# A change to a kernel

A Trainium2 kernel in raw Bass. Each change is traced through the code before it is run; then its result is given, and at the end why.

## The inputs

From the reference program:

~~~python
D_MODEL = 1024
BATCH = 1
SEQ = 512
DEPTH = 1
D_MIX = D_MODEL
D_A = D_MIX // 2
D_B = D_MIX - D_A
HEAD_DIM = 64
N_GROUPS_A = D_A // HEAD_DIM
N_GROUPS_B = D_B // HEAD_DIM
K_SHORT = 3
K_CONFORMER = 31
K_FFN = 3
D_FF = 2816
D_IN = 3 * D_A + 2 * D_B
RMS_EPS = 1e-6
LN_EPS = 1e-5
DEPTH_2 = 2
CHUNK = 64
N_MIXERS = 2
RET_HEADS = 4
RET_DK = D_MODEL // RET_HEADS
RET_DV = 2 * RET_DK
RET_QK = RET_HEADS * RET_DK
RET_VW = RET_HEADS * RET_DV
ROPE_BASE = 10000.0
ATT_HEADS = 16
ATT_DH = D_MODEL // ATT_HEADS
PAST_CHUNKS = 8
BAND_PAST = PAST_CHUNKS * CHUNK
BAND = (PAST_CHUNKS + 1) * CHUNK
MAX_REL = 256
REL_TABLE = MAX_REL + CHUNK
D_FF_2 = 4 * D_MODEL
EPS = 1e-6
_drawn_inputs = setup_inputs
def setup_inputs(seed=0):
    out = dict(first_inputs(seed))
    for name, value in second_inputs(seed + 1).items():
        if name != "x":
            out[name + "_2"] = value
    return out
def setup_inputs(seed=0):
    import zlib
    import numpy as np
    out = dict(_drawn_inputs(seed))
    spreads = {}
    factors = {'ln_b_b': 4.739,
     'ret_gn_g_2': 13.802,
     'att_rel_bias_2': 64.0,
     'mlp_norm_g_2': 4.615,
     'att_w_in_2': 3.485,
     'att_w_out_2': 3.43}
    for name, (base, spread) in spreads.items():
        noise = np.random.default_rng([zlib.crc32(name.encode()), seed]).standard_normal(out[name].shape)
        drawn = base * np.exp(spread * noise) if base else spread * noise
        out[name] = __import__('jax').numpy.asarray(drawn.astype(out[name].dtype))
    for name, factor in factors.items():
        out[name] = (out[name] * factor).astype(out[name].dtype)
    return out
~~~

## The kernel

This version passes the check below. Parts that the changes do not touch are left out, as marked.

~~~python
from contextlib import ExitStack
import concourse.bass as bass
from concourse import mybir
import numpy as np
F32 = mybir.dt.float32
F32R = mybir.dt.float32r
ALU = mybir.AluOpType
ACT = mybir.ActivationFunctionType
P = 128
SEQ = 512
D = 1024
KT = D // P
ST = SEQ // P
HALF = 128
FF = 2816
D_A = 512
TAPS = 31
PADC = TAPS // 2
UPW = SEQ + 2 * PADC
RET_HEADS = 4
ATT_HEADS = 16
MLP_CHUNKS = 4
# ... lines 23 to 27 left out
MASKED = -3.0e38
MIX_UNITS = 20
ROWS = {}
# ... lines 31 to 40 left out
FIRST_TAP = [0, 0, TENSOR_TAPS + POOL_TAPS, TENSOR_TAPS + POOL_TAPS]
MIX_IN_BLOCKS = MIX_UNITS // 2
# ... lines 43 to 49 left out
CONV_BANK = [5, 4, 5, 4]
# ... lines 51 to 54 left out
BY_KEY = [0, 640, 1024, 512]
BY_QUERY = [0, 1024, 128, 512]
PACKED = 1280
TURNED = ((4, 0, 512), (5, 512, 512), (6, 1024, 256))
# ... lines 59 to 64 stand in the diff
class Count:
    def __init__(self):
        self.n, self.turn, self.per = 0, None, 0
    def value(self, off=0):
        return self.n + off if self.turn is None else self.turn * self.per + (self.n + off)
    def beyond(self, k):
        return self.turn is not None or self.n > k
# ... lines 72 to 75 left out
        self.block, self.unit = Count(), Count()
        self.latest = None
    def made(self, sem, k=1):
        self.of[sem].n += k
        self.latest = sem
        return k
    def next(self, sem, k=1):
        self.of[sem].n += k
        return self.of[sem].value()
    def now(self, sem):
        return self.of[sem].value()
    def own(self):
        return self.latest, self.of[self.latest].value()
    def repeat(self, turns, body):
        every = [*self.of.values(), self.block, self.unit]
        before = [x.n for x in every]
        body(0)
        per = [x.n - b for x, b in zip(every, before)]
        if turns == 1:
            return
        with self.engine.Fori(1, turns) as i:
            for x, b, p in zip(every, before, per):
                x.n, x.per, x.turn = b, p, i
            body(i)
        for x, b, p in zip(every, before, per):
            assert x.n - b == p
            x.n, x.turn = b + turns * p, None
def build(nc, phases, x_in, w_in, w_out, w_gate, w_up, w_down, ret_w_in, ret_w_out, att_w_in,
# ... lines 104 to 107 left out
    with ctx:
        def sb(name, shape, dt=F32):
            return ctx.enter_context(nc.sbuf_tensor(name, shape, dt))
# ... lines 111 to 113 left out
        hh = sb("hid_hi", [P, KT, SEQ], F32R)
        hl = sb("hid_lo", [P, KT, SEQ], F32R)
        raw = sb("raw", [P, 2, 2048])
        wh = sb("w_hi", [P, 2, 2048], F32R)
# ... lines 118 to 123 stand in the diff
        kh, kl = k_parts[:, 0:2, :], k_parts[:, 2:4, :]
        av = sb("att_v", [P, ST, 512], F32R)
        pth = sb("probs_t_hi", [P, PACKED], F32R)
        ptl = sb("probs_t_lo", [P, PACKED], F32R)
        r_bc = sb("r_bc", [P, SEQ])
# ... lines 129 to 133 left out
        cols = sb("cols", [P, 64])
        with ExitStack() as early:
            work = early.enter_context(nc.sbuf_tensor("work", [P, 8448], F32))
            tap_w = early.enter_context(nc.sbuf_tensor("tap_w", [P, 4, 2, P], F32))
        sb("work_in_attention", [P, 7176])
        ko = sb("k_odd", [P, 4, SEQ], F32R)
        ps = ctx.enter_context(nc.psum_tensor("ps", [P, 8, SEQ], F32))
# ... lines 141 to 143 left out
        ms, root, rc, t4 = (cols[:, 4 * k:4 * k + 4] for k in range(4))
# ... lines 145 to 148 left out
        def part(at, *shape):
            n = int(np.prod(shape))
            v = work[:, at:at + n]
            return v if len(shape) == 1 else v.rearrange("p (a b) -> p a b", a=shape[0])
# ... lines 153 to 162 left out
        gpad, gconv, gact, hval = part(3072, 2, SEQ + 2), part(4100, 2, SEQ), part(5124, 2, SEQ), part(6148, 2, SEQ)
        cos, sin, decay = part(0, SEQ), part(512, SEQ), part(1024, RET_HEADS, SEQ)
        sg, o_sb, ptf = part(3072, 4, SEQ), part(5120, ST, SEQ), part(7168, PACKED)
# ... lines 166 to 171 stand in the diff
        def prow(name, r):
            at, n = ROWS[name]
            assert r < n if isinstance(r, int) else True
            if isinstance(r, int):
                return prm[:, at + r:at + r + 1]
            return prm[:, bass.ds(r + at, 1)]
        sems = []
        def sem(name):
            sems.append(ctx.enter_context(nc.semaphore(name)))
# ... lines 181 to 186 stand in the diff
        unit_taken = sem("unit_taken")
        x_added = sem("x_added")
        x_ready = sem("x_ready")
        hid_ready = sem("hid_ready")
        hi_made = sem("hi_made")
        curve_made = sem("curve_made")
        to_hi = sem("to_hi")
# ... lines 194 to 204 left out
        dve_step = sem("dve_step")
# ... lines 206 to 235 left out
        mix_ready = sem("mix_ready")
        turned_before_att = 4 * RET_HEADS if "ret" in phases else 0
# ... lines 238 to 244 stand in the diff
                return ("final", "final_norm_g_2", 0)
            return {"ffn": ("norm", "norm_ffn_g", 0), "ret": ("double", "mix_norm_g_2", 0),
                    "mlp0": ("norm", "mlp_norm_g_2", 0), "att": ("norm", "mix_norm_g_2", 8),
                    "mlp1": ("norm", "mlp_norm_g_2", 8)}[phases[k]]
        @block.sync
        def _(sp):
# ... lines 251 to 258 stand in the diff
                src = matrix.rearrange("(k p) f -> p k f", p=P)[:, rows, wide]
                sp.dma_start(dst, src).then_inc(w_landed[slot], c.made(w_landed[slot], 16))
                c.block.n += 1
# ... lines 262 to 264 left out
            def outs_k8(matrix, k0, nk=KT):
                for b in range(4):
                    load(matrix, k0, nk, 256 * b, 256)
            for f in phases:
# ... lines 269 to 281 left out
                    def chunk(i, tiles=8):
                        for b in range(tiles // 2):
                            load(w_gate, 0, KT, i * 1024 + 256 * b, 256)
                            load(w_up, 0, KT, i * 1024 + 256 * b, 256)
                        outs_k8(w_down, i * 8, tiles)
                    c.repeat(2, chunk)
                    chunk(2, 6)
                if f == "ret":
                    def head(h):
# ... lines 291 to 294 left out
                        for c0 in (4096, 4352):
                            load(ret_w_in, 0, KT, h * 512 + c0, 256)
# ... lines 297 to 319 stand in the diff
            sp.wait_ge(out_stored, 16 * KT)
        @block.gpsimd
        def _(pool):
            c = Counts(pool, sems)
            nc.gpsimd.memset(ones[:, :], 1.0).then_inc(ones_set, 1)
            def low_half(slot, half, signal=w_lo, tiles=slice(None)):
                cut = (slice(None), slot, tiles, slice(HALF * half, HALF * (half + 1)))
                view = [t[:, :, :].rearrange("p s (k c) -> p s k c", c=256)[cut] for t in (wl, raw, wh)]
                nc.gpsimd.tensor_tensor(view[0], view[1], view[2].bitcast(F32), ALU.subtract).then_inc(signal, c.made(signal))
# ... lines 329 to 343 left out
            def short_filter(t):
# ... lines 345 to 352 left out
                nc.gpsimd.tensor_tensor(y, y, r_bc[:, :], ALU.mult).then_inc(short_ready, c.made(short_ready))
            for signal, tiles in ((first_lo, slice(0, KT // 2)), (w_lo, slice(KT // 2, KT))):
                for half in range(2):
                    if signal is first_lo:
                        pool.wait_ge(w_hi, c.next(w_hi))
                    low_half(0, half, signal, tiles)
            for u in range(2, MIX_UNITS):
                next_half(u // 2 % 2, u % 2)
                if u in PARTS_BEHIND:
# ... lines 362 to 368 stand in the diff
        @block.tensor
        def _(pe):
            c = Counts(pe, sems)
            banks = [4]
            def product(o, a, b, first, last):
# ... lines 374 to 385 stand in the diff
                w = weights(slot, 256)
                for k in range(nk):
                    if between and k == nk // 2:
                        between()
                    a = [t[:, k, HALF * half:HALF * (half + 1)] for t in w]
                    mm = product(ps[:, c.unit.n % banks[0], :], a, [t[:, k, :] for t in rhs], k == 0, k == nk - 1)
                mm.then_inc(unit_done, c.made(unit_done))
# ... lines 393 to 399 stand in the diff
                    if ready and m == 0:
                        pe.wait_ge(ready, c.next(ready))
                    if last and (m, k) == (0, 3):
                        pe.wait_ge(*last)
                    f = half + 2 * m
                    a = [t[:, k, P * f:P * (f + 1)] for t in w]
                    bank = (2 * half if bank0 is None else bank0) + m
                    mm = product(ps[:, bank, :], a, [t[:, k0 + k, :] for t in rhs], k == 0, k == 3)
                mm.then_inc(unit_done, c.made(unit_done))
# ... lines 409 to 415 stand in the diff
                    s = 2 * half + m
                    for k in range(KT):
                        a = [t[:, k, P * s:P * (s + 1)] for t in lhs]
                        mm = product(ps[:, c.unit.n % banks[0], 256 * m:256 * (m + 1)], a, [t[:, k, :] for t in w],
                                     k == 0, k == KT - 1)
                mm.then_inc(unit_done, c.made(unit_done))
# ... lines 422 to 428 stand in the diff
                for s in (2 * half, 2 * half + 1):
                    for k in range(4):
                        a = [t[:, n // 2 * 4 + k, P * s:P * (s + 1)] for t in X]
                        mm = product(ps[:, s, :], a, [t[:, k, :] for t in w], n < 2 and k == 0, n >= 2 and k == 3)
                mm.then_inc(unit_done, c.made(unit_done))
# ... lines 434 to 469 left out
            X, H = (xh, xl), (hh, hl)
            def unit_pair(rhs, nk=KT, order=None, ready=None, fresh=False, across=False, between=None, early=None):
                order = order or list(range(nk))
                late = nk // 2
                for part in (order[:-late], order[-late:]):
                    for n in range(2):
                        if between and n and part[0] != order[0]:
                            between()
                        first = part[0] == order[0]
                        if first:
# ... lines 480 to 491 stand in the diff
                            if n == 0:
                                pe.wait_ge(ready, c.next(ready))
                            a = [t[:, k, HALF * half:HALF * (half + 1)] for t in w]
                            mm = product(ps[:, (c.unit.n + n) % banks[0], :], a, [t[:, k, :] for t in rhs],
                                         k == order[0], k == order[-1])
                        if not first:
                            mm.then_inc(unit_done, c.made(unit_done))
# ... lines 499 to 512 left out
            for f in phases:
# ... lines 514 to 545 left out
                    def chunk(i, tiles=8, first=False):
                        if first:
                            first_units(order, plain=True)
                        for _ in range(4 if first else 0, 2 * tiles):
                            unit8(X)
                        unit_pair(H, tiles, ready=hid_ready)
                        for _ in range(6):
                            unit8(H, tiles)
# ... lines 554 to 557 left out
                if f == "ret":
                    def head(h, first=False):
# ... lines 560 to 591 left out
                        for j in range(4):
                            for i in range(ST):
                                mm = nc.tensor.transpose(ps[:, 4 + j, P * i:P * (i + 1)],
                                                         o_sb[:, i, P * j:P * (j + 1)], ident[:, :])
                            mm.then_inc(turned, c.made(turned))
                        unit8(X)
                        unit4(H, 0, ready=hid_ready, fresh=2)
                        for _ in range(3):
                            unit4(H, 0)
                    head(0, True)
# ... lines 602 to 618 stand in the diff
                        slot0 = (c.unit.n - n) // 2 % 2
                        unit8(X, slot=(slot0 + n % 2) % 2, half=n // 2, ahead=(1, 2, 0, 1)[n], between=between)
                    def unit4_narrow(n):
# ... lines 622 to 718 left out
        def _(act):
# ... lines 720 to 727 left out
            def convert(n=1):
                for _ in range(n):
                    place = c.of[w_hi]
                    halves = place.n
# ... lines 732 to 741 stand in the diff
                convert()
            def make_root():
                act.wait_ge(to_curve, c.next(to_curve))
                nc.scalar.activation(root, ms, ACT.Sqrt).then_inc(curve_made, c.made(curve_made))
            def make_roots():
                act.wait_ge(to_curve, c.next(to_curve))
                nc.scalar.activation(ps[:, 5, :], ps[:, 4, :], ACT.Sqrt).then_inc(curve_made, c.made(curve_made))
# ... lines 749 to 761 stand in the diff
                if kind == "final":
                    nc.scalar.activation(x[:, d, :], x[:, d, :], ACT.Copy, scale=prow(name, row + d)).then_inc(hi_made, c.made(hi_made))
                    return
                nc.scalar.activation(x[:, d, :], x[:, d, :], ACT.Copy, scale=prow("norm_final_g", d)).then_inc(act_step, c.made(act_step))
                act.wait_ge(act_step, c.now(act_step))
                nc.scalar.activation(xh[:, d, :], x[:, d, :], ACT.Copy, scale=prow(name, row + d)).then_inc(hi_made, c.made(hi_made))
                nc.scalar.activation(square_bank(place, 1), x[:, d, :], ACT.Square).then_inc(curve_made, c.made(curve_made))
            def out_units8(prepare=None):
                for d in range(KT):
                    if d < KT - 1:
                        after_unit()
                    if prepare:
                        act.wait_ge(unit_taken, c.unit.value(0 if d < KT - 1 else 1))
                        prep(d, d, *prepare)
                after_unit()
# ... lines 777 to 801 left out
            def load_bias(h):
                for p0, n in ((0, 448), (64, SEQ)):
                    act.dma_start(bias[p0:p0 + 64, h % 4, 0:n], bias_dram[h, p0:p0 + 64, 0:n]).then_inc(bias_landed[h % 4], 16)
# ... lines 805 to 821 left out
            for f in phases:
# ... lines 823 to 895 left out
                if f == "ret":
# ... lines 897 to 938 left out
                    head(0)
                    head(1)
# ... lines 941 to 957 stand in the diff
                    chunk(MLP_CHUNKS - 1, nxt)
                if f == "att":
                    banks[0] = 2
                    make_root()
                    def qk_done(n):
                        act.wait_ge(unit_done, c.next(unit_done))
                        c.unit.n += 1
                        convert((1, 0, 2, 1)[n])
                    def qk_hi(n, later=0):
                        act.wait_ge(unit_taken, c.unit.value(-later))
# ... lines 968 to 1076 left out
        def _(dve):
# ... lines 1078 to 1080 left out
            def bank():
                return ps[:, c.unit.n % banks[0], :]
# ... lines 1083 to 1128 left out
            def factor():
                spread_factor()
                V.tensor_copy(r_bc[:, :], ps[:, 5, :]).then_inc(dve_step, c.made(dve_step))
                dve.wait_ge(dve_step, c.now(dve_step))
            def input_lo(d, name, row):
                dve.wait_ge(hi_made, c.next(hi_made))
                V.scalar_tensor_tensor(xl[:, d, :], x[:, d, :], prow(name, row + d), xh[:, d, :].bitcast(F32),
                                       ALU.mult, ALU.subtract).then_inc(x_ready, c.made(x_ready))
            def start_sums(prepare):
# ... lines 1138 to 1148 stand in the diff
                    add_squares(r_bc, 1, stats_in if last else dve_step)
                else:
                    add_squares(ssq, 0, stats_in if last else dve_step)
# ... lines 1152 to 1171 stand in the diff
                    V.tensor_tensor(x[:, d, :], x[:, d, :], bank(), ALU.add).then_inc(unit_taken, c.made(unit_taken))
                    if prepare:
                        finish_tile(NATURAL, d, prepare)
                    c.unit.n += 1
            def out_units4(prepare=None, between=None):
                for n, d in enumerate(K4_ORDER):
                    half, m = n // 2 % 2, n % 2
                    if m == 0:
                        dve.wait_ge(unit_done, c.next(unit_done))
# ... lines 1181 to 1196 left out
            def hid_lo(k, src):
                dve.wait_ge(hi_made, c.next(hi_made))
                V.tensor_tensor(hl[:, k, :], src, hh[:, k, :].bitcast(F32), ALU.subtract).then_inc(hid_ready, c.made(hid_ready))
# ... lines 1200 to 1218 left out
            for f in phases:
# ... lines 1220 to 1354 left out
                if f == "ret":
# ... lines 1356 to 1461 left out
                    def v_unit(n):
                        dve.wait_ge(unit_done, c.next(unit_done))
                        dve.wait_ge(hi_made, c.next(hi_made))
                        for s in (2 * n - 4, 2 * n - 3):
                            i = V.scalar_tensor_tensor(hl[:, 4 + s, :], ps[:, s, :], rc[:, s:s + 1], hh[:, 4 + s, :].bitcast(F32),
                                                       ALU.mult, ALU.subtract)
                            if s % 2:
                                i.then_inc(unit_taken, c.made(unit_taken, 3 if n == 2 else 1))
# ... lines 1470 to 1472 left out
                    head(0, first=True)
                    head(1)
# ... lines 1475 to 1497 stand in the diff
                    factor()
                    def value_lo():
                        dve.wait_ge(unit_done, c.next(unit_done))
                        dve.wait_ge(hi_made, c.next(hi_made))
                        half = c.unit.n % 2
# ... lines 1503 to 1630 left out
    half = D // RET_HEADS // 2
# ... lines 1632 to 1640 left out
def program(nc, a, phases=PHASES):
# ... lines 1642 to 1665 left out
~~~

## The check

Each version is built for the chip and then run in the instruction-level simulator with its race detector on. The run must end, and the outputs must be finite and agree with the reference within bounds. A version can fail by a data race, a semaphore race, a deadlock, NaN or inf, wrong values, a read of memory that it has not written, or a refusal by the build. The simulator fills memory that was never written with NaN and refuses most reads of bytes that still belong to an earlier tile.

## Change 1, to the kernel above

~~~diff
--- before.py
+++ after.py
@@ -59,6 +59,12 @@
 SCORES = {0: (2, 0), 2: (2, 128), 3: (3, 0), 1: (6, 256)}
 K4_ORDER = [0, 2, 1, 3, 4, 6, 5, 7]
 NATURAL = list(range(KT))
+QUARTERS = ("b11", "b21", "t1", "b22", "t2", "t3", "t4")
+BLOCK_KINDS = {"mix": ["raw"] * 14, "ffn": ["raw"] * 34, "ret": ["raw"] * 32, "att": ["raw"] * 16,
+               "mlp0": (["raw"] * 4 + list(QUARTERS)) * MLP_CHUNKS, "mlp1": (["raw"] * 4 + list(QUARTERS)) * MLP_CHUNKS}
+ADDED_TO = {"b11": (0, 0), "b21": (0, 0), "t1": (1, 1), "b22": (0, 1), "t2": (0, 1), "t3": (1, 1), "t4": (1, 0)}
+IN_A = ("b11", "t2", "t3", "t4")
+LAST_TILES = [4, 6, 5, 7, 0, 2, 1, 3]
 def taps_after(u):
     g = u - FIRST_TAP_UNIT
     return range(g, min(g + 1, TENSOR_TAPS)) if g >= 0 else range(0)
@@ -118,6 +124,9 @@
         wl = sb("w_lo", [P, 2, 2048], F32R)
         with ExitStack() as early:
             pieces = early.enter_context(nc.sbuf_tensor("filter_pieces", [P, 17 * SEQ], F32))
+        with ExitStack() as early:
+            combined = early.enter_context(nc.sbuf_tensor("combined", [P, 6144], F32R))
+            down_0 = early.enter_context(nc.sbuf_tensor("down_0", [P, 2048], F32))
         qh = sb("q_hi", [P, 2, SEQ], F32R)
         ql = sb("q_lo", [P, 2, SEQ], F32R)
         k_parts = sb("k_parts", [P, 4, SEQ], F32R)
@@ -166,6 +175,24 @@
         final_square = part(5124, SEQ)
         def square_bank(place, which):
             return ps[:, 4 + 2 * (place % 2) + which, :]
+        down = [down_0[:, :], part(2048, 2048), part(4096, 2048), part(0, 2048)]
+        down_of = {"b11": down[0], "b22": down[2], "b21": down[3], "t1": down[0], "t3": down[1]}
+        even_sq, a12_sq = part(7172, SEQ), part(7684, 256)
+        combined_hi, combined_lo = (combined[:, at:at + 3072].rearrange("p (n k c) -> p n k c", n=3, k=4) for at in (0, 3072))
+        in_psum = ps[:, 4:8, :]
+        def operand(kind, k):
+            if kind in ("b21", "t4"):
+                cut = slice(0, 256) if kind == "b21" else slice(256, 512)
+                return hh[:, k, cut], hl[:, k, cut]
+            if kind in ("t1", "t2"):
+                cut = slice(0, 256) if kind == "t1" else slice(256, 512)
+                return hh[:, 4 + k, cut], hl[:, 4 + k, cut]
+            n = ("b11", "t3", "b22").index(kind)
+            return combined_hi[:, n, k, :], combined_lo[:, n, k, :]
+        def halves_of(block, half):
+            return block.rearrange("p (k c) -> p k c", c=256)[:, :, HALF * half:HALF * (half + 1)]
+        def psum_half(half):
+            return in_psum.rearrange("p b (k c) -> p (b k) c", c=256)[:, :, HALF * half:HALF * (half + 1)]
         bias, probs, mixed = part(0, 4, SEQ), part(2048, 2, PACKED), [part(4608, SEQ), part(5124, SEQ)]
         def av_part(s, which):
             return av[:, s, :].rearrange("p (h c d) -> p h c d", h=4, c=2)[:, :, which, :]
@@ -181,6 +208,21 @@
             return sems[-1]
         w_landed = [sem(f"w_landed{i}") for i in range(2)]
         bias_landed = [sem(f"bias_landed{i}") for i in range(4)]
+        down_landed = [sem(f"down_landed{i}") for i in range(4)]
+        t1_made = sem("t1_made")
+        t1_copied = sem("t1_copied")
+        t2_made = sem("t2_made")
+        t3_made = sem("t3_made")
+        t_lo = sem("t_lo")
+        even_made = sem("even_made")
+        s3_made = sem("s3_made")
+        s3_hi = sem("s3_hi")
+        odd_made = sem("odd_made")
+        s_made = sem("s_made")
+        s_hi = sem("s_hi")
+        a11_ready = sem("a11_ready")
+        a12_ready = sem("a12_ready")
+        s_ready = sem("s_ready")
         w_hi = sem("w_hi")
         w_lo = sem("w_lo")
         unit_done = sem("unit_done")
@@ -238,7 +280,17 @@
         pt_before_att = ST * RET_HEADS if "ret" in phases else 0
         qk_before_att = 2 * RET_HEADS if "ret" in phases else 0
         block = ctx.enter_context(nc.Block())
-        n_blocks = sum({"mix": 14, "ffn": 34, "ret": 32, "mlp0": 32, "att": 16, "mlp1": 32}[f] for f in phases)
+        plan = [kind for f in phases for kind in BLOCK_KINDS[f]]
+        n_blocks = len(plan)
+        raw_blocks = [b for b in range(n_blocks) if plan[b] == "raw"]
+        lows = [0]
+        for kind in plan:
+            for _ in range(2):
+                lows.append(lows[-1] + (kind not in ("t2", "t4")))
+        def turn_of(b):
+            return plan[:b].count(plan[b])
+        def begins(f):
+            return sum(len(BLOCK_KINDS[g]) for g in phases[:phases.index(f)])
         def next_prep(f):
             k = phases.index(f) + 1
             if k == len(phases):
@@ -251,8 +303,10 @@
             c = Counts(sp, sems)
             def load(matrix, k0, nk, c0, width):
                 slot = c.block.n % 2
-                if c.block.beyond(1):
+                if c.block.turn is not None:
                     sp.wait_ge(w_lo, 2 * c.block.value(-1))
+                elif c.block.n > 1:
+                    sp.wait_ge(w_lo, lows[2 * raw_blocks[c.block.n - 2] + 2])
                 dst = raw[:, slot, 0:nk * width].rearrange("p (k c) -> p k c", k=nk)
                 rows = slice(k0, k0 + nk) if isinstance(k0, int) else bass.ds(k0, nk)
                 wide = slice(c0, c0 + width) if isinstance(c0, int) else bass.ds(c0, width)
@@ -297,23 +351,42 @@
                         outs_k4(ret_w_out, h * 4)
                     c.repeat(RET_HEADS, head)
                 if f == "att":
-                    def group(g):
+                    for g in range(4):
                         for c0 in (0, 1024, 2048):
                             load(att_w_in, 0, KT, g * 256 + c0, 256)
-                    def group_pair(gp):
-                        group(gp * 2)
-                        group(gp * 2 + 1)
-                    c.repeat(2, group_pair)
                     outs_k4(att_w_out, 0)
                     outs_k4(att_w_out, 4)
                 if f in ("mlp0", "mlp1"):
                     m = int(f[-1])
-                    def chunk(i, m=m):
+                    def load_quarter(i, q, rows, cols, turn):
+                        src = w2[m].rearrange("(k p) f -> p k f", p=P)
+                        sp.dma_start(down[q].rearrange("p (k c) -> p k c", k=4),
+                                     src[:, i * 8 + rows:i * 8 + 8:2, 512 * cols:512 * (cols + 1)]).then_inc(down_landed[q], 16)
+                    def load_quarters(i):
+                        turn = MLP_CHUNKS * m + i
+                        here = begins(f) + 11 * (i - 1)
+                        if i == 0:
+                            sp.wait_ge(unit_done, 2 * begins(f))
+                        else:
+                            sp.wait_ge(w_lo, lows[2 * (here + 4 + QUARTERS.index("t1")) + 2])
+                            sp.wait_ge(t1_copied, turn)
+                        load_quarter(i, 0, 0, 0, turn)
+                        if i:
+                            sp.wait_ge(t2_made, 4 * turn)
+                        load_quarter(i, 3, 1, 0, turn)
+                        if i:
+                            sp.wait_ge(t3_made, 2 * turn)
+                            sp.wait_ge(w_lo, lows[2 * (here + 4 + QUARTERS.index("t3")) + 2])
+                        load_quarter(i, 1, 0, 1, turn)
+                        load_quarter(i, 2, 1, 1, turn)
+                    for i in range(MLP_CHUNKS):
                         for b in range(4):
+                            if i and b == 2:
+                                load_quarters(i)
                             load(w1[m], 0, KT, i * 1024 + 256 * b, 256)
-                        outs_k8(w2[m], i * 8)
-                    c.repeat(MLP_CHUNKS, chunk)
-            assert c.block.n == n_blocks
+                        if i == 0:
+                            load_quarters(0)
+            assert c.block.n == len(raw_blocks)
             for ready, n in enumerate(OUT_BY_SP):
                 sp.wait_ge(out_ready, ready + 1)
                 sp.dma_start(out[P * n:P * (n + 1), :], x[:, n, :]).then_inc(out_stored, 16)
@@ -362,7 +435,28 @@
                     long_part(*PARTS_BEHIND[u])
                 if u in SHORT_BEHIND:
                     short_filter(SHORT_BEHIND[u])
-            c.repeat((n_blocks - MIX_IN_BLOCKS) // 2, pair)
+            plain = (plan + ["b11"]).index("b11") - 4
+            c.repeat((plain - MIX_IN_BLOCKS) // 2, pair)
+            for b in range(plain, n_blocks):
+                kind = plan[b]
+                for half in range(2):
+                    c.next(w_hi)
+                    if kind in ("t2", "t4"):
+                        continue
+                    pool.wait_ge(w_hi, 2 * b + half + 1)
+                    source = raw[:, raw_blocks.index(b) % 2, :] if kind == "raw" else down_of[kind]
+                    nc.gpsimd.tensor_tensor(halves_of(wl[:, b % 2, :], half), halves_of(source, half),
+                                            halves_of(wh[:, b % 2, :], half).bitcast(F32), ALU.subtract).then_inc(
+                        w_lo, c.made(w_lo))
+                if kind == "b11":
+                    pool.wait_ge(w_lo, lows[2 * b + 2])
+                    pool.wait_ge(down_landed[1], 16 * (turn_of(b) + 1))
+                    for cut in (slice(0, 1024), slice(1024, 2048)):
+                        nc.gpsimd.tensor_tensor(down[0][:, cut], down[1][:, cut], down[0][:, cut], ALU.subtract).then_inc(t1_made, 1)
+                if kind == "b22":
+                    pool.wait_ge(t1_made, 2 * (turn_of(b) + 1))
+                    for cut in (slice(0, 1024), slice(1024, 2048)):
+                        nc.gpsimd.tensor_tensor(down[1][:, cut], down[2][:, cut], down[1][:, cut], ALU.subtract).then_inc(t3_made, 1)
             pool.wait_ge(r_copied, 1)
             for n in OUT_BY_POOL:
                 nc.gpsimd.tensor_tensor(x[:, n, :], x[:, n, :], r_bc[:, :], ALU.mult).then_inc(pool_ready, 1)
@@ -374,12 +468,15 @@
                 nc.tensor.matmul(o, a[0], b[0], start=first, stop=False, skip_group_check=True)
                 nc.tensor.matmul(o, a[0], b[1], start=False, stop=False, skip_group_check=True)
                 return nc.tensor.matmul(o, a[1], b[0], start=False, stop=last, skip_group_check=True)
+            def low(ahead):
+                n = c.unit.value(ahead)
+                return lows[n] if isinstance(n, int) else n
             def weights(slot, width):
                 return [t[:, slot, :].rearrange("p (k c) -> p k c", c=width) for t in (wh, wl)]
             def unit8(rhs, nk=KT, fresh=None, slot=None, half=None, ahead=1, between=None):
                 slot = c.unit.n // 2 % 2 if slot is None else slot
                 half = c.unit.n % 2 if half is None else half
-                pe.wait_ge(w_lo, c.unit.value(ahead))
+                pe.wait_ge(w_lo, low(ahead))
                 others = banks[0] - 1 if fresh is None else fresh
                 if c.unit.beyond(others):
                     pe.wait_ge(unit_taken, c.unit.value(-others))
@@ -393,7 +490,7 @@
                 c.unit.n += 1
             def unit4(rhs, k0, ready=None, fresh=1, bank0=None, last=None):
                 slot, half = c.unit.n // 2 % 2, c.unit.n % 2
-                pe.wait_ge(w_lo, c.unit.value(1))
+                pe.wait_ge(w_lo, low(1))
                 pe.wait_ge(unit_taken, c.unit.value(-fresh))
                 w = weights(slot, 512)
                 for m, k in [(m, k) for tiles in ((0, 1, 2), (3,)) for m in range(2) for k in tiles]:
@@ -409,7 +506,7 @@
                 c.unit.n += 1
             def unit_v(lhs):
                 slot, half = c.unit.n // 2 % 2, c.unit.n % 2
-                pe.wait_ge(w_lo, c.unit.value(2 - half))
+                pe.wait_ge(w_lo, low(2 - half))
                 pe.wait_ge(unit_taken, c.unit.value(1 - banks[0]))
                 w = weights(slot, 256)
                 for m in range(2):
@@ -422,7 +519,7 @@
                 c.unit.n += 1
             def unit_value(n):
                 slot, half = c.unit.n // 2 % 2, c.unit.n % 2
-                pe.wait_ge(w_lo, c.unit.value(2 - half))
+                pe.wait_ge(w_lo, low(2 - half))
                 if n < 2:
                     pe.wait_ge(unit_taken, c.unit.value(n - 2))
                 w = weights(slot, 512)
@@ -480,12 +577,12 @@
                             if early:
                                 pe.wait_ge(early, n + 1)
                             else:
-                                pe.wait_ge(w_lo, c.unit.value(1 + (2 * n if across else n)))
+                                pe.wait_ge(w_lo, low(1 + (2 * n if across else n)))
                             others = 1 if fresh else banks[0] - 1 - n
                             if c.unit.beyond(others):
                                 pe.wait_ge(unit_taken, c.unit.value(-others))
                         elif early:
-                            pe.wait_ge(w_lo, c.unit.value(1 + n))
+                            pe.wait_ge(w_lo, low(1 + n))
                         slot, half = (c.unit.n // 2 + n) % 2 if across else c.unit.n // 2 % 2, 0 if across else n
                         w = weights(slot, 256)
                         for k in part:
@@ -602,17 +699,41 @@
                     c.repeat(RET_HEADS - 1, head)
                     order = K4_ORDER
                 if f in ("mlp0", "mlp1"):
+                    def quarter(kind, turn, half, banks_of):
+                        if kind in ("t2", "t4"):
+                            pe.wait_ge(t_lo, 4 * turn + (1 if kind == "t2" else 3) + half)
+                        else:
+                            pe.wait_ge(w_lo, low(1))
+                        back = {"b11": 4, "b21": 4, "t2": 8}.get(kind, 2)
+                        pe.wait_ge(unit_taken, c.unit.value(1 - back))
+                        w = weights(c.unit.n // 2 % 2, 512)
+                        bank = banks_of["a" if kind in IN_A else "c"][half]
+                        opens, ends = kind in ("b11", "b21", "t1"), kind in ("b21", "b22", "t4")
+                        ready = {"b11": a11_ready, "b21": a12_ready, "t4": a12_ready}.get(kind, s_ready)
+                        for m in range(2):
+                            for k in range(4):
+                                if half == 0 and m == 0:
+                                    pe.wait_ge(ready, 4 * turn + k + 1)
+                                d = P * (half + 2 * m)
+                                mm = product(ps[:, bank, 256 * m:256 * (m + 1)], [t[:, k, d:d + P] for t in w], operand(kind, k),
+                                             opens and m == 0 and k == 0, ends and k == 3)
+                        mm.then_inc(unit_done, c.made(unit_done))
+                        c.unit.n += 1
                     def chunk(i, first=False):
+                        turn = MLP_CHUNKS * int(f[-1]) + i
                         if first:
                             first_units(order, plain=True)
                         for _ in range(4 if first else 0, 8):
                             unit8(X)
-                        unit_pair(H, ready=hid_ready)
-                        for _ in range(6):
-                            unit8(H)
+                        n = c.unit.n
+                        banks_of = {"a": (n % 4, (n + 1) % 4), "c": ((n + 2) % 4, (n + 3) % 4)}
+                        for kind in QUARTERS:
+                            for half in range(2):
+                                quarter(kind, turn, half, banks_of)
                     chunk(0, True)
-                    c.repeat(MLP_CHUNKS - 1, chunk)
-                    order = NATURAL
+                    for i in range(1, MLP_CHUNKS):
+                        chunk(i)
+                    order = LAST_TILES
                 if f == "att":
                     banks[0] = 2
                     def qk_unit(n, between=None):
@@ -732,10 +853,26 @@
                     if place.turn is None and halves >= 2 * n_blocks:
                         return
                     slot, half = halves // 2 % 2, halves % 2
-                    act.wait_ge(w_landed[slot], place.value(-(halves % 4)) * 4 + 16)
-                    cut = (slice(None), slot, slice(None), slice(HALF * half, HALF * (half + 1)))
-                    view = [t[:, :, :].rearrange("p s (k c) -> p s k c", c=256)[cut] for t in (wh, raw)]
-                    nc.scalar.activation(view[0], view[1], ACT.Copy).then_inc(w_hi, c.made(w_hi))
+                    kind = "raw" if place.turn is not None else plan[halves // 2]
+                    if kind == "raw":
+                        r = raw_blocks.index(halves // 2) if place.turn is None else None
+                        at = place.value(-(halves % 4)) * 4 + 16 if r is None else 16 * (r // 2 + 1)
+                        act.wait_ge(w_landed[slot if r is None else r % 2], at)
+                        source = halves_of(raw[:, slot if r is None else r % 2, :], half)
+                    else:
+                        turn = turn_of(halves // 2)
+                        source = psum_half(half) if kind in ("t2", "t4") else halves_of(down_of[kind], half)
+                    if kind in ("b11", "b21", "b22"):
+                        act.wait_ge(down_landed[{"b11": 0, "b21": 3, "b22": 2}[kind]], 16 * (turn + 1))
+                    if kind == "t1":
+                        act.wait_ge(t1_made, 2 * (turn + 1))
+                    if kind == "t3":
+                        act.wait_ge(t3_made, 2 * (turn + 1))
+                    if kind in ("t2", "t4"):
+                        act.wait_ge(t2_made, 4 * turn + (2 if kind == "t2" else 4))
+                        if half:
+                            act.wait_ge(t_lo, 4 * turn + (1 if kind == "t2" else 3))
+                    nc.scalar.activation(halves_of(wh[:, slot, :], half), source, ACT.Copy).then_inc(w_hi, c.made(w_hi))
             def after_unit():
                 act.wait_ge(unit_done, c.next(unit_done))
                 c.unit.n += 1
@@ -749,13 +886,13 @@
             def hi_of(dst, src):
                 act.wait_ge(to_hi, c.next(to_hi))
                 nc.scalar.activation(dst, src, ACT.Copy).then_inc(hi_made, c.made(hi_made))
-            def prep(d, place, kind, name, row):
+            def prep(d, place, kind, name, row, bank=None):
                 if kind == "norm":
                     nc.scalar.activation(xh[:, d, :], x[:, d, :], ACT.Copy, scale=prow(name, row + d)).then_inc(hi_made, c.made(hi_made))
                 last = kind == "final" and place == KT - 1
                 signal = last_square if last else curve_made
-                nc.scalar.activation(final_square if last else square_bank(place, 0), x[:, d, :], ACT.Square).then_inc(
-                    signal, c.made(signal))
+                nc.scalar.activation(final_square if last else square_bank(place, 0) if bank is None else ps[:, bank, :],
+                                     x[:, d, :], ACT.Square).then_inc(signal, c.made(signal))
                 if kind == "norm":
                     return
                 act.wait_ge(signal, c.now(signal))
@@ -941,17 +1078,52 @@
                     head(2)
                     head(3, nxt)
                 if f in ("mlp0", "mlp1"):
+                    def even_tile(j):
+                        act.wait_ge(unit_taken, c.unit.value(0))
+                        nc.scalar.activation(ps[:, 4, 0:256], hval[:, 0, 0:256], ACT.Square)
+                        nc.scalar.activation(even_sq, hval[:, 0, :], ACT.Square)
+                        nc.scalar.activation(combined_hi[:, 0, j, :], hval[:, 0, 0:256], ACT.Square).then_inc(even_made, c.made(even_made))
+                        act.wait_ge(s3_made, c.next(s3_made))
+                        nc.scalar.activation(combined_hi[:, 1, j, :], ps[:, 4, 256:512], ACT.Copy).then_inc(s3_hi, c.made(s3_hi))
+                    def odd_tile(j):
+                        act.wait_ge(unit_taken, c.unit.value(0))
+                        nc.scalar.activation(ps[:, 5, :], hval[:, 1, :], ACT.Square)
+                        nc.scalar.activation(a12_sq, hval[:, 1, 0:256], ACT.Square)
+                        nc.scalar.activation(hh[:, j, :], hval[:, 1, :], ACT.Square).then_inc(odd_made, c.made(odd_made))
+                        act.wait_ge(s_made, c.next(s_made))
+                        nc.scalar.activation(hh[:, 4 + j, :], ps[:, 6, :], ACT.Copy)
+                        nc.scalar.activation(combined_hi[:, 2, j, :], ps[:, 7, 0:256], ACT.Copy).then_inc(s_hi, c.made(s_hi))
+                    def chunk(i, prepare=None, first=False):
+                        turn = MLP_CHUNKS * int(f[-1]) + i
+                        for u in range(8):
+                            if first and u < 2:
+                                if u == 0:
+                                    after_unit()
+                                    after_unit()
+                                    c.unit.n -= 1
+                                else:
+                                    c.unit.n += 1
+                            else:
+                                after_unit()
+                            (odd_tile if u % 2 else even_tile)(u // 2)
+                        for u in range(14):
+                            after_unit()
+                            if u == 1:
+                                act.wait_ge(s_ready, 4 * (turn + 1))
+                                nc.scalar.activation(in_psum, down[0].rearrange("p (b c) -> p b c", c=SEQ), ACT.Copy).then_inc(
+                                    t1_copied, c.made(t1_copied))
+                            if prepare and f == "mlp0" and "att" in phases and u in (7, 8):
+                                act.wait_ge(t2_made, 4 * (turn + 1))
+                                act.wait_ge(w_lo, lows[c.unit.n])
+                                for h in (2 * (u - 7), 2 * (u - 7) + 1):
+                                    load_bias(h)
+                            if prepare and u >= 10:
+                                act.wait_ge(unit_taken, c.unit.value(0))
+                                for n in (2 * (u - 10), 2 * (u - 10) + 1):
+                                    prep(LAST_TILES[n], n, *prepare, bank=4 + n % 4)
+                    make_roots()
                     if f == "mlp0" and "att" in phases:
                         act.wait_ge(bias_spread, 16 * BIAS_PIECES)
-                        for h in range(4):
-                            load_bias(h)
-                    def chunk(i, prepare=None, first=False):
-                        for u in range(8):
-                            for _ in range((2, 0, 1, 1, 1, 1, 1, 1)[u] if first else 1):
-                                after_unit()
-                            hi_of(hh[:, u, :], hval[:, u % 2, :])
-                        out_units8(prepare)
-                    make_roots()
                     chunk(0, first=True)
                     chunk(1)
                     chunk(2)
@@ -1138,11 +1310,12 @@
                 if prepare[0] == "double":
                     V.memset(r_bc[:, :], 0.0).then_inc(dve_step, c.made(dve_step))
                 V.memset(ssq[:, :], 0.0).then_inc(dve_step, c.made(dve_step))
-            def sum_squares(place, prepare, last):
+            def sum_squares(place, prepare, last, four=False):
                 def add_squares(total, which, signal):
                     dve.wait_ge(curve_made, c.next(curve_made))
                     dve.wait_ge(*c.own())
-                    V.tensor_tensor(total[:, :], total[:, :], square_bank(place, which), ALU.add).then_inc(
+                    square = ps[:, 4 + place % 4, :] if four else square_bank(place, which)
+                    V.tensor_tensor(total[:, :], total[:, :], square, ALU.add).then_inc(
                         signal, c.made(signal))
                 if prepare[0] == "double":
                     add_squares(ssq, 0, dve_step)
@@ -1152,20 +1325,20 @@
             def next_lo(d, prepare):
                 if prepare[0] != "final":
                     input_lo(d, *prepare[1:])
-            def finish_tile(order, n, prepare):
+            def finish_tile(order, n, prepare, four=False):
                 final = prepare[0] == "final"
                 if n == 0:
                     start_sums(prepare)
                 elif n < KT - 1:
-                    sum_squares(n - 1, prepare, False)
+                    sum_squares(n - 1, prepare, False, four)
                     next_lo(order[n - 1], prepare)
                 elif final:
-                    sum_squares(n - 1, prepare, True)
+                    sum_squares(n - 1, prepare, True, four)
                 else:
                     next_lo(order[n - 1], prepare)
                     next_lo(order[n], prepare)
-                    sum_squares(n - 1, prepare, False)
-                    sum_squares(n, prepare, True)
+                    sum_squares(n - 1, prepare, False, four)
+                    sum_squares(n, prepare, True, four)
             def out_units8(prepare=None):
                 for d in range(KT):
                     dve.wait_ge(unit_done, c.next(unit_done))
@@ -1475,23 +1648,91 @@
                     head(2)
                     head(3, nxt)
                 if f in ("mlp0", "mlp1"):
-                    if f == "mlp0" and "att" in phases:
-                        V.memset(bias[0:64, :, 448:512], MASKED).then_inc(dve_step, c.made(dve_step))
+                    def relu(u):
+                        dve.wait_ge(unit_done, c.next(unit_done))
+                        V.scalar_tensor_tensor(hval[:, u % 2, :], bank(), 0.0, r_bc[:, :], ALU.max, ALU.mult).then_inc(
+                            unit_taken, c.made(unit_taken))
+                        c.unit.n += 1
+                    def even_lo(j):
+                        dve.wait_ge(even_made, c.next(even_made))
+                        V.tensor_tensor(combined_lo[:, 0, j, :], ps[:, 4, 0:256], combined_hi[:, 0, j, :].bitcast(F32),
+                                        ALU.subtract).then_inc(a11_ready, c.made(a11_ready))
+                        V.tensor_tensor(ps[:, 4, 256:512], ps[:, 4, 0:256], even_sq[:, 256:512], ALU.subtract).then_inc(
+                            s3_made, c.made(s3_made))
+                    def odd_lo(j):
+                        dve.wait_ge(s3_hi, c.next(s3_hi))
+                        V.tensor_tensor(combined_lo[:, 1, j, :], ps[:, 4, 256:512], combined_hi[:, 1, j, :].bitcast(F32),
+                                        ALU.subtract).then_inc(dve_step, c.made(dve_step))
+                        dve.wait_ge(odd_made, c.next(odd_made))
+                        V.tensor_tensor(hl[:, j, :], ps[:, 5, :], hh[:, j, :].bitcast(F32), ALU.subtract).then_inc(
+                            a12_ready, c.made(a12_ready))
+                        V.tensor_tensor(ps[:, 6, 0:256], ps[:, 5, 256:512], even_sq[:, 256:512], ALU.add).then_inc(
+                            dve_step, c.made(dve_step))
+                        dve.wait_ge(dve_step, c.now(dve_step))
+                        V.tensor_tensor(ps[:, 6, 256:512], ps[:, 6, 0:256], even_sq[:, 0:256], ALU.subtract).then_inc(
+                            dve_step, c.made(dve_step))
+                        dve.wait_ge(dve_step, c.now(dve_step))
+                        V.tensor_tensor(ps[:, 7, 0:256], a12_sq, ps[:, 6, 256:512], ALU.subtract).then_inc(
+                            s_made, c.made(s_made))
+                    def sums_lo(j):
+                        dve.wait_ge(s_hi, c.next(s_hi))
+                        V.tensor_tensor(hl[:, 4 + j, :], ps[:, 6, :], hh[:, 4 + j, :].bitcast(F32), ALU.subtract).then_inc(
+                            dve_step, c.made(dve_step))
+                        V.tensor_tensor(combined_lo[:, 2, j, :], ps[:, 7, 0:256], combined_hi[:, 2, j, :].bitcast(F32),
+                                        ALU.subtract).then_inc(s_ready, c.made(s_ready))
+                    def from_psum(source):
+                        for at in range(0, 4, 2):
+                            V.tensor_tensor(ps[:, 4 + at:6 + at, :], source[:, SEQ * at:SEQ * (at + 2)].rearrange("p (b c) -> p b c", b=2),
+                                            ps[:, 4 + at:6 + at, :], ALU.subtract).then_inc(t2_made, c.made(t2_made))
+                    def psum_lo(b, half):
+                        dve.wait_ge(w_hi, 2 * b + half + 1)
+                        V.tensor_tensor(halves_of(wl[:, b % 2, :], half), psum_half(half),
+                                        halves_of(wh[:, b % 2, :], half).bitcast(F32), ALU.subtract).then_inc(t_lo, c.made(t_lo))
                     def chunk(i, prepare=None):
                         for u in range(8):
+                            relu(u)
+                            if u % 2:
+                                odd_lo(u // 2)
+                            else:
+                                if u:
+                                    sums_lo(u // 2 - 1)
+                                even_lo(u // 2)
+                        sums_lo(3)
+                        n0 = c.unit.n
+                        block = n0 // 2
+                        for u in range(14):
+                            kind, half = QUARTERS[u // 2], u % 2
+                            where = (n0 + half + (0 if kind in IN_A else 2)) % 4
+                            cols, rows = ADDED_TO[kind]
+                            d = 4 * rows + half
                             dve.wait_ge(unit_done, c.next(unit_done))
-                            h = hval[:, u % 2, :]
-                            dve.wait_ge(*c.own())
-                            V.scalar_tensor_tensor(h, bank(), 0.0, r_bc[:, :], ALU.max, ALU.mult).then_inc(unit_taken, c.made(unit_taken))
-                            dve.wait_ge(unit_taken, c.now(unit_taken))
+                            dve.wait_ge(unit_taken, c.unit.value(-1))
+                            tiles = x[:, d:d + 3:2, 256 * cols:256 * (cols + 1)]
+                            V.tensor_tensor(tiles, tiles, ps[:, where, :].rearrange("p (m c) -> p m c", m=2), ALU.add).then_inc(
+                                unit_taken, c.made(unit_taken))
                             c.unit.n += 1
-                            V.tensor_tensor(h, h, h, ALU.mult).then_inc(to_hi, c.made(to_hi))
-                            if u:
-                                hid_lo(u - 1, hval[:, (u - 1) % 2, :])
-                        hid_lo(KT - 1, hval[:, 1, :])
-                        out_units8(prepare)
+                            if u == 2:
+                                dve.wait_ge(t1_copied, c.next(t1_copied))
+                                dve.wait_ge(down_landed[2], 16 * (MLP_CHUNKS * int(f[-1]) + i + 1))
+                                from_psum(down[2])
+                            if u in (4, 5):
+                                psum_lo(block + 4, half)
+                            if u == 5:
+                                dve.wait_ge(down_landed[3], 16 * (MLP_CHUNKS * int(f[-1]) + i + 1))
+                                dve.wait_ge(t_lo, c.now(t_lo))
+                                from_psum(down[3])
+                                if prepare and f == "mlp0" and "att" in phases:
+                                    dve.wait_ge(w_lo, lows[2 * (block + 1) + 2])
+                                    dve.wait_ge(t2_made, c.now(t2_made))
+                                    V.memset(bias[0:64, :, 448:512], MASKED).then_inc(dve_step, c.made(dve_step))
+                            if u in (8, 9):
+                                psum_lo(block + 6, half)
+                            if prepare and u >= 10:
+                                for n in (2 * (u - 10), 2 * (u - 10) + 1):
+                                    finish_tile(LAST_TILES, n, prepare, True)
                     factor_rows()
-                    c.repeat(MLP_CHUNKS - 1, chunk)
+                    for i in range(MLP_CHUNKS - 1):
+                        chunk(i)
                     chunk(MLP_CHUNKS - 1, nxt)
                 if f == "att":
                     banks[0] = 2
~~~

### Trace

1. Hunks in order.
 - Constants: the MLP down product becomes seven quarter blocks; each chunk has 4 raw + 7.
 - SBUF: `combined` (6144) and `down_0` (2048) sit in a closed `early` stack, over `qh` onward.
 - Views: `down`, `even_sq`, `a12_sq`, `in_psum` (banks 4-7).
 - Fourteen semaphore names (17 semaphores), and `plan`, `lows`, `raw_blocks`.
 - SP: waits on `lows`, att unrolled, `load_quarters`.
 - Pool: loop cut at `plain`, then unrolled, making t1 and t3.
 - PE: `low()`, `quarter`, order `LAST_TILES`.
 - ACT: `convert` by kind, even/odd tiles, `prep(bank)`, bias loads moved.
 - DVE: `relu`, tile sums, `from_psum`, `psum_lo`, four-bank sums.

2. Is the algebra right? Even tiles give A11, A21 (token halves); odd give A12, A22. Bank 4 holds A11 and S3=A11-A21. Bank 6 holds S1=A22+A21 and S2=S1-A11. Bank 7 holds S4=A12-S2. Weights: t1=`down[1]-down[0]`=B12-B11, t3=B22-B12, t2=`down[2]`-t1, and t4=B21-t2, already negated. Bank a collects P1, +P6, +P7, +A22(B21-T2). Bank c holds P2, then restarts with P5 and adds P3. `ADDED_TO` gives C11=P1+P2, C12=(P5+P3)+(P1+P6), C22=P5+(P1+P6+P7), C21=the last. This is Winograd's form with every sign correct. `src[:, i*8+rows:i*8+8:2, ...]` matches even/odd hidden tiles.

3. Layout: `halves_of` takes columns 128·half of each 256 group; `quarter` reads d=128(half+2m) of each 512 row, the same columns. `psum_half` has eight 256 groups over four banks, equal to a 2048 block.

4. Space: `combined`+`down_0`=8192 words, `qh..ptl`=1024+1024+2048+2048+1280+1280=8704, and `pieces` is 8704. `r_bc` follows, so it is not covered. In `work`, down[2] ends at 6144, hval runs 6148-7172, even_sq to 7684, a12_sq to 7940, under 8448. Nothing grows.

5. Aliases with ret and att: could a quarter land on live data? `sp.wait_ge(unit_done, 2 * begins(f))` (160, then 280) waits for all earlier units, whose output products consumed what was built from pth, sg and probs. `combined_hi` is written after an MLP unit's `unit_done`. Hidden lines could hold a later reader; the printed ones show none.

6. Counts: begins are mlp0 80, att 124, mlp1 140, total 184; raw total 128. `plain`=80, so Pool repeats 35 pairs from block 10, ending at 80. Chunk 1 of mlp0 begins at block 91 (w slot 1) while raw index 84 is raw slot 0; ACT and Pool both use `raw_blocks.index(b) % 2`. Its landed target is 16·43, since 42 earlier loads used that slot. Does `low()` go wrong in a loop? It returns the raw count there; printed repeats lie before mlp0, where lows[n]=n. The att loops of PE and ACT are left out.

7. Matmul banks, first quarter unit n. b11 waits taken ≥ n-3, releasing unit n-4. b21 (n+2) waits n-1, releasing n-2. t1 (n+4) waits n+3, so b21's half is read. b22 (n+6) waits n+5. t2 (n+8) with back 8 waits n+1. t3 waits n+9, t4 n+11. The next chunk's unit n+16 uses bank n%4 and waits n+13, after t4 half 0. The start flag falls only at m=0,k=0; the Trainium skill's PSUM page says it clears bits over the whole bank, so the other 256 columns overwrite on first touch.

8. ACT/DVE use of banks 4-7. `even_made` on the third Square precedes DVE's reads of bank 4; `s3_made` precedes ACT's read of columns 256-511; DVE then waits `s3_hi`. Bank 6 steps are separated by `dve.wait_ge` on `dve_step`; bank 7 by `s_made`, `s_hi`. Even tile j+1 overwrites bank 4 only after `unit_taken` of relu 2j+2, which DVE issues after `odd_lo(j)`, and DVE is strict FIFO. Each DVE instruction has at most one PSUM input.

9. hval: relu(u) lost the `own()` wait. Tile 2 rewrites hval[0]; `even_lo(0)` has waited `even_made`, after all three ACT reads. Odd tiles are closed by `odd_made`. The r_bc read of relu(0) formerly had that wait too; `factor` ends by waiting its `dve_step`, but the body of `factor_rows` is left out. This remains the one open removed wait.

10. Weight chain, quarter units u. ACT converts half u+4 ahead: t1 at the two b11 units, t2 at u=4,5, t3 at 6,7, t4 at 8,9. At u=1 ACT waits `s_ready` 4(turn+1) and copies t1 to banks 4-7. DVE at u=2 waits `t1_copied`, gives t2_made 4turn+2. ACT's t2 half 0 needs that; DVE's `psum_lo` waits w_hi; ACT's half 1 waits t_lo 4turn+1; then DVE waits `c.now(t_lo)` before t4. ACT and DVE alternate, so neither a bank conflict nor a cycle appears. t4 repeats this at u=8,9 with 4turn+3. PE's t2 waits 4turn+1 and 4turn+2.

11. Pool: t1 follows both b11 lows, so ACT has read down[0]; down_landed[1] is waited. t3 follows b22's lows. ACT waits 2(turn+1). SP reloads down[0] after t1's lows and `t1_copied`, down[3] after t2_made 4turn, down[1] and down[2] after t3's lows. For i=1 these fall between raw loads 85 and 86; blocks 91, 92, needed at u=10..13, are already issued. No cycle.

12. x: `unit_taken` ≥ N-1 releases unit N-2, and same-tile adds are at least two units apart (u=0 with u=2, u=6 with u=8). Tiles finish as 4,6 (u=10), 5,7, 0,2, 1,3, equal to `LAST_TILES`. Squares: n=4 at u=12 reuses bank 4; place 0 was summed at u=10. n=7 reuses bank 7; place 3 was summed at n=4, u=12, before unit u=13's add. The last final square goes to 5124, over down[2], whose readers finished by t3.

13. Bias: the memset waits b21's lows and t2_made; `load_bias` waits t2_made 4(turn+1) and lows[n0+8], so down[3] is free. The two bias regions do not overlap, and `bias_spread` is still waited beforehand.

14. Forecast: no printed line yields a fault. The riskiest new access is ACT and DVE sharing banks 4-7 for t2 and t4, closed by `act.wait_ge(t_lo, ...)` with `dve.wait_ge(w_hi, 2 * b + half + 1)`. What remains is the unseen `factor_rows` ordering, which would be a race, and the att loops. A pass is expected.

Verdict before the run: it passes the check (chance of passing: 72 in 100).

### Result

The version passed the check. It also gave the right result on a Trainium2 chip.

## Why change 1 passed

A near version failed with a data race:

~~~text
RaceCondition: Single-core race (core 0)
READ(x) without proper synchronization with prior op WRITE(x) which is DVE instruction #783, but this READ is only synchronized with DVE instructions through #780.
Prior Instruction I-15646 : DVE TensorTensor wait:S[unit_done]>=169 out=[dt.float32@x_set:[[4096, 128], [1024, 2], [1, 256]]] in=[dt.float32@x_set:[[4096, 128], [1024, 2], [1, 256]], dt.float32@ps_set:[[4096, 128], [1, 512]]] op=AluOpType.add  update:S[unit_taken]++1
[cut]
~~~

From that version to this one:

~~~diff
--- before.py
+++ after.py
@@ -63,5 +63,5 @@
 BLOCK_KINDS = {"mix": ["raw"] * 14, "ffn": ["raw"] * 34, "ret": ["raw"] * 32, "att": ["raw"] * 16,
                "mlp0": (["raw"] * 4 + list(QUARTERS)) * MLP_CHUNKS, "mlp1": (["raw"] * 4 + list(QUARTERS)) * MLP_CHUNKS}
-ADDED_TO = {"b11": (0, 0), "b21": (0, 0), "t1": (1, 1), "b22": (1, 0), "t2": (1, 0), "t3": (1, 1), "t4": (0, 1)}
+ADDED_TO = {"b11": (0, 0), "b21": (0, 0), "t1": (1, 1), "b22": (0, 1), "t2": (0, 1), "t3": (1, 1), "t4": (1, 0)}
 IN_A = ("b11", "t2", "t3", "t4")
 LAST_TILES = [4, 6, 5, 7, 0, 2, 1, 3]
@@ -1707,4 +1707,5 @@
                             d = 4 * rows + half
                             dve.wait_ge(unit_done, c.next(unit_done))
+                            dve.wait_ge(unit_taken, c.unit.value(-1))
                             tiles = x[:, d:d + 3:2, 256 * cols:256 * (cols + 1)]
                             V.tensor_tensor(tiles, tiles, ps[:, where, :].rearrange("p (m c) -> p m c", m=2), ALU.add).then_inc(
@@ -1719,4 +1720,5 @@
                             if u == 5:
                                 dve.wait_ge(down_landed[3], 16 * (MLP_CHUNKS * int(f[-1]) + i + 1))
+                                dve.wait_ge(t_lo, c.now(t_lo))
                                 from_psum(down[3])
                                 if prepare and f == "mlp0" and "att" in phases:
~~~

The easiest place to break was the running add into `x`. The units of `b11` and `b21` both go to `ADDED_TO` (0, 0), so u=0 and u=2 read and write the same tiles 0 and 2, columns 0 to 255.

The line that keeps this right is `dve.wait_ge(unit_taken, c.unit.value(-1))`. In the first MLP chunk n0 is 168. At u=2 the wait asks for 169, which only the completed add of u=0 supplies.

The near version lacked that line, and its run raced. The message names as prior write an add that waits `S[unit_done]>=169`, which is u=0, and it covers two tiles of 256 columns. The reader is not named; likely it is the add of u=2, the next access to those bytes. Its wait on `unit_done` comes from matmuls that had not waited for the add of u=0, so it did not cover DVE instruction #783.

The rule is that issue order on the Vector engine does not order a read after its own earlier write. The race detector enforces it, as the message shows. The Trainium skill's VectorE page agrees: the DRAIN does not make a same-engine read-after-write safe, and a semaphore does.

Elsewhere the pair `t_lo` and `w_hi` alternates ACT and DVE on banks 4 to 7.

The trace in hindsight. The forecast was right. Step 12 decided it: the wait at N-1 releases unit N-2, and adds to the same tiles are at least two units apart. Step 14 instead ranked the sharing of banks 4 to 7 as the riskiest access; the near run points to `x`.

Step 1 is false in "Fourteen semaphore names (17 semaphores)". The diff adds 14 single names plus `down_landed` with four, so 15 names and 18 semaphores. Nothing rested on it.

Steps 6 and 9 stopped at left-out lines, the att loops and the body of `factor_rows`, and step 5 at possible hidden readers. The simulator pass settles those doubts for the simulator, and the separate chip run gave the right result.

To carry over. When an accumulation into SBUF is split so that nearby Vector instructions read and write the same tiles, check that each is ordered after the earlier add, for example by a wait on a semaphore that add raises, since a wait on the matmul's semaphore does not by itself order them.
